# A change to a kernel

A Trainium2 kernel in raw Bass. Each change is traced through the code before it is run; then its result is given, and at the end why.

## The inputs

From the reference program:

~~~python
D_MODEL = 1024
BATCH = 1
SEQ = 1024
DEPTH = 1
DEC_BATCH = 8
DEC_SEQ = 1
PAST_LEN = 2048
PAGE_SIZE = 128
HEAD_DIM = 64
NSA_HEADS = 8
NSA_GROUPS = 2
HPG = NSA_HEADS // NSA_GROUPS
ROT_DIM = HEAD_DIM // 4
ROPE_THETA = 500000.0
CMP_BLK = 32
CMP_STRIDE = 16
CMP_HID = HEAD_DIM
SLC_BLK = 64
N_SEL = 16
WINDOW = 512
Q_BLK = 128
HG_HEADS = 4
HG_FDIM = 128
HG_IDIM = 128
HG_CHUNK = 64
D_FF = 2816
CONV_W = 3
EPS = 1e-6
NEG = -1e30
NSA_WIDTH = NSA_HEADS * HEAD_DIM
KV_WIDTH = NSA_GROUPS * HEAD_DIM
HG_FWIDTH = HG_HEADS * HG_FDIM
HG_IWIDTH = HG_HEADS * HG_IDIM
IN_SPLITS = (NSA_WIDTH, KV_WIDTH, KV_WIDTH, KV_WIDTH, KV_WIDTH, KV_WIDTH, KV_WIDTH, 3 * NSA_HEADS,
             HG_FWIDTH, HG_FWIDTH, HG_IWIDTH, HG_IWIDTH, D_MODEL, D_MODEL)
N_IN = sum(IN_SPLITS)
kernel_name = 'nsa_hgrn2_gated_hybrid_step'
~~~

The reference program's inputs, by name, type and shape:

~~~text
x_prompt: float32 [1, 1024, 1024]
x_sample: float32 [8, 1, 1024]
cache_cmp_k: float32 [1, 160, 128, 2, 64]
cache_cmp_v: float32 [1, 160, 128, 2, 64]
cache_slc_k: float32 [1, 160, 128, 2, 64]
cache_slc_v: float32 [1, 160, 128, 2, 64]
cache_win_k: float32 [1, 8, 512, 2, 64]
cache_win_v: float32 [1, 8, 512, 2, 64]
state_hgrn: float32 [1, 8, 4, 128, 128]
state_ffn_conv: float32 [1, 8, 2, 2816]
page_table: int32 [8, 16]
c_prompt: float32 [1, 1024]
c_sample: float32 [8, 1024]
ada_w: float32 [1, 1024, 6144]
ada_b: float32 [1, 6144]
norm_attn: float32 [1, 1024]
norm_ffn: float32 [1, 1024]
w_in: float32 [1, 1024, 5400]
q_gain: float32 [1, 64]
k_gain: float32 [1, 3, 64]
cmp_w1: float32 [1, 2, 2048, 64]
cmp_w2: float32 [1, 2, 64, 64]
cmp_pe: float32 [1, 2, 32, 64]
hg_lb: float32 [2, 512]
hg_norm: float32 [1, 128]
w_br_nsa: float32 [1, 512, 1024]
w_br_hg: float32 [1, 512, 1024]
w_out: float32 [1, 1024, 1024]
w_up: float32 [1, 1024, 5632]
conv_w: float32 [1, 3, 2816]
conv_b: float32 [1, 2816]
w_down: float32 [1, 2816, 1024]
~~~

## The kernel

This version passes the check below. Parts that the changes do not touch are left out, as marked.

~~~python
import math
import numpy as np
import concourse.bass as bass
import concourse.mybir as mybir
F32 = mybir.dt.float32
F32R = mybir.dt.float32r
BF16 = mybir.dt.bfloat16
I32 = mybir.dt.int32
U32 = mybir.dt.uint32
U8 = mybir.dt.uint8
ALU = mybir.AluOpType
ACT = mybir.ActivationFunctionType
AX = mybir.AxisListType
P = 128
D = 1024
KT = D // P
SEQ = 1024
NB = 8
TOK = SEQ + NB
TT = SEQ // P
CH = TOK // 3
HD = 64
NH = 8
NG = 2
HPG = NH // NG
CMP_STRIDE = 16
NSUB_P = SEQ // CMP_STRIDE
NC_P = NSUB_P - 1
# ... lines 29 to 36 left out
NS_S = PAST // SLC + 1
WIN = 512
HGH = 4
DFF = 2816
FT = DFF // P
EPS = 1e-6
X3 = 4128
# ... lines 44 to 48 left out
class Core:
    pass
class Unit:
    def __init__(self, kind, t, h, lo, n, last):
        self.kind, self.t, self.h, self.lo, self.n, self.last = kind, t, h, lo, n, last
# ... lines 54 to 57 left out
        self.sem, self.base, self.n, self.per = sem, 0, 0, None
    def link(self, eng, ins):
        self.n += 1
        ins.then_inc(self.sem, 1)
        eng.wait_ge(self.sem, self.base + self.n)
    def enter(self, i, per):
        self.before = self.base + self.n
# ... lines 65 to 71 left out
    add = np.zeros((P, 2, P), np.float32)
# ... lines 73 to 106 left out
def allocate(nc):
# ... lines 108 to 122 left out
    s.ring, s.ring_short = region("ring", 8192)
    s.work, s.work_short = region("work", 25904)
    s.ident = sb("ident", [P, P], F32)
    s.identb = sb("identb", [P, P], BF16)
    s.ones = sb("ones", [P, P], F32)
    s.add = sb("add", [P, 2, P], BF16)
# ... lines 129 to 138 left out
    s.psall = nc.alloc_psum_tensor("psall", [P, 8 * 512], F32)
    s.ps = [s.psall[:, 512 * i:512 * (i + 1)] for i in range(8)]
    s.stage_sems = []
    def sem(name):
        s.stage_sems.append(nc.alloc_semaphore(name))
        return s.stage_sems[-1]
    s.sem = sem
# ... lines 146 to 148 left out
    s.oN = view(s.work, 0, 4, TOK)
    s.oH = view(s.work, 4128, 4, TOK)
    s.qT = view(s.work, 8256, 4, TOK)
    s.ksT = view(s.work, 12384, TOK)
    s.kwT = view(s.work, 13416, TOK)
    s.vkv = view(s.work, 14448, TT + 1, 2, P)
    s.vhi = view(s.work, 16752, TT + 1, 512)
    s.gates = view(s.work, 21360, TT + 1, 24)
    s.kcT = view(s.work, 21576, NB + 1, P)
    s.vc = view(s.work, 22728, NB + 1, P)
    return s
def wait(eng, sem, value):
    if not isinstance(value, int) or value > 0:
        eng.wait_ge(sem, value)
def recycle(nc, s):
    nc.clear_and_free_semaphores(s.stage_sems)
    nc.all_engine_barrier()
    s.stage_sems.clear()
def view(t, start, *shape):
    n = 1
    for x in shape:
        n *= x
# ... lines 171 to 177 stand in the diff
def high(eng, hi, src):
    return eng.tensor_copy(hi, src)
def low(eng, lo, src, hi):
    return eng.tensor_tensor(lo, src, hi, ALU.subtract)
def product(pe, out, w, x, first, last):
    pe.matmul(out, w[0], x[0], start=first, stop=False)
    pe.matmul(out, w[0], x[1], start=False, stop=False)
    return pe.matmul(out, w[1], x[0], start=False, stop=last)
class Norm:
    def __init__(self, s, name, A, shift, t, lo, sq, logs, rstd, part, banks):
        self.s, self.A, self.shift, self.t, self.lo = s, A, shift, t, lo
        self.sq, self.logs, self.rstd, self.part, self.banks = sq, logs, rstd, part, banks
        self.squared, self.summed, self.rstd_ready = (s.sem(f"{name}_{x}") for x in ("squared", "summed", "rstd"))
        self.scaled, self.hi_ready, self.ready = (s.sem(f"{name}_{x}") for x in ("scaled", "hi", "ready"))
    def square(self, act, k):
        wait(act, self.summed, k - 1)
        act.activation(self.sq[k % 2], self.s.xT[:, k, :], ACT.Square).then_inc(self.squared, 1)
    def sum(self, pe, k):
        pe.wait_ge(self.squared, k + 1)
        for c in range(3):
            last = pe.matmul(self.s.ps[self.banks[c]][:, 0:CH], self.s.ones[:, :], self.sq[k % 2][:, c * CH:(c + 1) * CH],
                             start=(k == 0), stop=(k == KT - 1))
        last.then_inc(self.summed, 1)
    def root(self, act):
        s = self.s
        act.wait_ge(self.summed, KT)
        for c in range(3):
            last = act.activation(self.logs[:, c * CH:(c + 1) * CH], s.ps[self.banks[c]][:, 0:CH], ACT.Ln,
                                  bias=s.eps[:, 0:1], scale=1.0 / D)
        s.act_chain.link(act, last)
        act.activation(self.rstd, self.logs, ACT.Exp, scale=-0.5).then_inc(self.rstd_ready, 1)
        act.wait_ge(self.rstd_ready, 1)
    def take_high(self, act):
        s = self.s
        for k in range(KT):
            act.wait_ge(self.scaled, k + 1)
            act.activation(s.hT[:, k, 0:SEQ], self.t[:, k, 0:SEQ], ACT.Identity,
                           bias=s.mod[:, self.shift + k, 0:1]).then_inc(self.hi_ready, 1)
    def scale_and_take_low(self, v):
        s, ch, t = self.s, self.s.dve_chain, self.t
        dec = slice(SEQ, TOK)
        part = self.part
        ch.link(v, v.tensor_tensor(part, s.xT[:, :, dec], self.A[:, :, 1:NB + 1], ALU.mult))
# ... lines 221 to 224 left out
        def take_low(k):
            v.wait_ge(self.hi_ready, k + 1)
            v.scalar_tensor_tensor(out=self.lo[:, k, 0:SEQ], in0=t[:, k, 0:SEQ], scalar=s.mod[:, self.shift + k, 0:1],
                                   in1=s.hT[:, k, 0:SEQ], op0=ALU.add, op1=ALU.subtract).then_inc(self.ready, 1)
# ... lines 229 to 234 left out
def stage_modulation(nc, s, T, norm, projections):
    x_tm = view(s.work, 0, TT + 1, D)
    rows = view(s.work, 9216, P)
# ... lines 238 to 250 left out
    with nc.Block() as block:
        @block.sync
        def _(sp):
            sp.dma_start(s.ident[:, :], T["c_ident"]).then_inc(c_in, 16)
            sp.dma_start(c_tm[0:1, :], T["c_prompt"]).then_inc(c_in, 16)
            sp.dma_start(c_tm[1:NB + 1, :], T["c_sample"]).then_inc(c_in, 16)
            for n in range(PANELS):
                wait(sp, panel_used, n - 3)
# ... lines 259 to 267 left out
        def _(act):
            act.dma_start(rows[0:48, :], T["ada_b"][0].rearrange("(r p) -> r p", p=P)).then_inc(x_in, 16)
            act.dma_start(rows[48:56, :], T["norm_attn"][0].rearrange("(r p) -> r p", p=P)).then_inc(x_in, 16)
            act.dma_start(rows[56:64, :], T["norm_ffn"][0].rearrange("(r p) -> r p", p=P)).then_inc(x_in, 16)
            act.dma_start(rows[64:72, :], T["hg_lb"].rearrange("a (r p) -> (a r) p", p=P)).then_inc(x_in, 16)
            act.dma_start(rows[72:73, :], T["hg_norm"]).then_inc(x_in, 16)
# ... lines 274 to 282 left out
            for g in range(1, NGRP, 2):
                t, half = g // 2, g % 2
# ... lines 285 to 295 left out
        def _(pe):
# ... lines 297 to 314 left out
            for g in range(NGRP):
                t, half = g // 2, g % 2
# ... lines 317 to 338 left out
        def _(v):
# ... lines 340 to 353 left out
            for g in range(0, NGRP, 2):
                t, half = g // 2, g % 2
# ... lines 356 to 368 left out
    ch = s.dve_chain
# ... lines 370 to 375 left out
        self.raw = [view(home[g % 2], 4096, KT, w) for g, (_, w) in enumerate(self.groups)]
        self.hi, self.lo = ([short[g % 2](at, KT, w) for g, (_, w) in enumerate(self.groups)] for at in (0, 4096))
# ... lines 378 to 389 left out
def stage_token_major(nc, s, T, weights, norm):
    groups, raw, w_hi, w_lo, w_loaded = weights.groups, weights.raw, weights.hi, weights.lo, weights.loaded
# ... lines 392 to 403 left out
    normed, turned, turn_read = s.sem("t_normed"), s.sem("t_turned"), s.sem("t_turn_read")
# ... lines 405 to 407 left out
    with nc.Block() as block:
# ... lines 409 to 448 left out
            def turn(u):
                g, t = u // NT, u % NT
                if u < 0 or g > 2:
                    return
                n = rows_of(t)
                pe.wait_ge(normed, u + 1)
                if u >= 2:
                    pe.wait_ge(turn_read, u - 1)
                out = s.ps[6 + u % 2]
                if g == 0:
                    for j in range(HPG):
                        last = pe.transpose(out[:, j * P:j * P + n], qn[u % 3][0:n, j * P:(j + 1) * P],
                                            s.ident[0:n, 0:n])
                else:
                    at = 256 if g == 1 else 0
                    last = pe.transpose(out[:, 0:n], qn[u % 3][0:n, at:at + P], s.ident[0:n, 0:n])
                last.then_inc(turned, 1)
# ... lines 466 to 543 left out
        def _(v):
# ... lines 545 to 551 left out
            for u in range(3 * NT):
# ... lines 553 to 558 left out
                if g == 0:
                    kinds, heads, gain, out = NG, HPG, 0, qn[u % 3]
                elif g == 1:
                    kinds, heads, gain, out = 2, NG, 1, qn[u % 3]
                else:
                    kinds, heads, gain, out = 1, NG, 3, qn[u % 3]
# ... lines 565 to 572 left out
                shape = (n, kinds, heads, HD)
# ... lines 574 to 601 left out
def stage_compress(nc, s, T):
    rows = [view(s.ring, 2048 * a, CMP_STRIDE, P) for a in range(2)]
    pairs = [view(s.ring, 4096 + 2048 * a, NG, 8, P) for a in range(2)]
# ... lines 605 to 618 left out
    turned, mixed, made = s.sem("c_turned"), s.sem("c_mixed"), s.sem("c_made")
# ... lines 620 to 644 left out
    with nc.Block() as block:
        @block.sync
        def _(sp):
# ... lines 648 to 657 left out
            for a, src in enumerate((T["p_ck"], T["p_cv"])):
                sp.dma_start(rows[a][0:NSUB_P].rearrange("p t c -> p (t c)"),
                             src[0, 0].rearrange("(n t) g d -> n (t g d)", t=CMP_STRIDE)).then_inc(prompt_in[a], 16)
        @block.gpsimd
        def _(pool):
            pool.wait_ge(idx_ready, 1)
            for b in range(NB):
                for a, src in enumerate((T["cache_cmp_k"], T["cache_cmp_v"])):
                    pool.wait_ge(turned, 4 * (2 * b + a) + 4)
# ... lines 667 to 671 left out
        def _(pe):
            pe.wait_ge(small, 160)
            pe.transpose(s.ps[6][:, 0:32], pe_rows[0:32, :], s.ident[0:32, 0:32]).then_inc(pe_terms, 1)
# ... lines 675 to 682 left out
            def turn(q, a, n):
                pe.wait_ge(*((prompt_in[a], 16) if isinstance(q, int) and q == 0 else (rows_in[a], 16 * q)))
                for bank in range(4):
                    wait(pe, evac_a if bank % 2 else evac_v, 2 * (2 * q + a - 1) + bank // 2 + 1)
                    for j in range(4):
                        last = pe.transpose(s.ps[bank][:, j * P:j * P + n], rows[a][0:n, 4 * bank + j, :],
                                            s.ident[0:n, 0:n])
                    last.then_inc(turned, 1)
            def mix(q, a, n):
                pe.wait_ge(evac_a, 2 * (2 * q + a) + 2)
                pe.wait_ge(evac_v, 2 * (2 * q + a) + 2)
                wait(pe, summed, 2 * q + a - 1)
# ... lines 695 to 698 left out
            def make(q, a, n):
                m = n - 1
                pe.wait_ge(gelu, 2 * q + a + 1)
                wait(pe, placed, 2 * q + a - 1)
# ... lines 703 to 711 left out
        def evacuate(eng, copy, done, banks):
            def run(q, a, n):
                wait(eng, mixed, 2 * q + a - 1)
                for bank in banks:
                    eng.wait_ge(turned, 4 * (2 * q + a) + bank + 1)
                    src = view(s.ps[bank], 0, 2, 2, P)
# ... lines 718 to 724 left out
        def _(act):
            act.wait_ge(pe_terms, 1)
            def lift_gelu(q, a, n):
                m = n - 1
                act.wait_ge(mixed, 2 * q + a + 1)
                wait(act, summed, 2 * q + a - 1)
                src = view(s.ps[4 + a], 0, NG, P)
                act.activation(lifted[a][0:HD, :, 0:m], src[HD:P, :, 1:n], ACT.Identity,
                               bias=pe_h[0:HD, a:a + 1]).then_inc(lift, 1)
                act.wait_ge(summed, 2 * q + a + 1)
                wait(act, made, 2 * q + a - 1)
                act.activation(act_h[a][0:HD, :, 0:m], hid[a][0:HD, :, 0:m], ACT.Gelu_apprx_tanh).then_inc(gelu, 1)
            act.wait_ge(pe_read, 2)
            pipeline(act, evacuate(act, lambda o, i: act.activation(o, i, ACT.Copy), evac_a, (1, 3)), lift_gelu, nothing)
        @block.vector
        def _(v):
# ... lines 741 to 746 left out
            v.tensor_copy(view(s.work, X3 + 256, 32), s.ps[6][:, 0:32]).then_inc(pe_read, 1)
            v.wait_ge(pe_terms, 2)
            v.tensor_copy(pe_h[0:HD, :], s.ps[7][0:HD, 0:2]).then_inc(pe_read, 1)
            def add(q, a, n):
                m = n - 1
                v.wait_ge(lift, 2 * q + a + 1)
                wait(v, gelu, 2 * q + a - 1)
                src = view(s.ps[4 + a], 0, NG, P)
                v.tensor_tensor(hid[a][0:HD, :, 0:m], src[0:HD, :, 0:m], lifted[a][0:HD, :, 0:m],
                                ALU.add).then_inc(summed, 1)
            def place(q, a, n):
                m = n - 1
                v.wait_ge(made, 2 * q + a + 1)
                if a == 0:
                    keys = s.kcT.rearrange("p q n -> p (q n)")
                    for g in range(NG):
                        half = slice(g * HD, (g + 1) * HD)
                        last = v.tensor_copy(keys[half, bass.ds(q * P, m)], s.ps[6][half, g * P:g * P + m])
                else:
                    values = s.vc.rearrange("p q n -> p (q n)")
                    last = v.tensor_copy(values[0:m, bass.ds(q * P, P)], s.ps[7][0:m, 0:P])
# ... lines 768 to 822 stand in the diff
            sp.dma_start(cmp_add_f, T["c_cmp_add"]).then_inc(masks_in, 16)
# ... lines 824 to 999 stand in the diff
    buf = [view(s.ring, 2048 * i, 16, P) for i in range(BUFS)]
    of = [(b + 2) % BUFS for b in range(NB)]
    win_keys = [view(s.ring, 512 * b, 4, P) for b in range(NB)]
    win_vals = [view(s.ring, 4096 + 512 * b, 4, P) for b in range(NB)]
    keysT = [view(s.work, 8256 + 2048 * i, 16, P) for i in range(2)]
    win_keysT = [view(s.work, 8256 + 512 * b, 4, P) for b in range(NB)]
    scT = view(s.work, 12384, 16, ROWS)
    prT = view(s.work, 13408, 16, ROWS)
    win_scT, win_prT = view(s.work, 15544, 4, ROWS), view(s.work, 15800, 4, ROWS)
    rows = view(s.work, X3, 2048)[0:ROWS]
    Y = X3 + 2048
    qbd = view(s.work, Y, ROWS)
    knew = view(s.work, Y + 64, 2, NB)
    gate = view(s.work, Y + 80, 3)[0:ROWS]
    own = view(s.work, Y + 88, NB)[0:ROWS]
    over = view(s.work, Y + 96, NS_S)
# ... lines 1016 to 1020 left out
    grp = view(s.work, Y + 448, NB * NG)
# ... lines 1022 to 1031 left out
    turned, evac_v, evac_a = s.sem("d_turned"), s.sem("d_evac_v"), s.sem("d_evac_a")
# ... lines 1033 to 1036 left out
    o_rows = view(s.work, X3, NB, P)[0:NH]
    O = s.psall[0:NH, 6 * 512:8 * 512].rearrange("p (b c) -> p b c", c=P)
    with nc.Block() as block:
        @block.sync
        def _(sp):
            for b in range(NB):
                sp.dma_start(win_keys[b], T["cache_win_k"][0, b].rearrange("(p t) g d -> p t (g d)", t=4)).then_inc(wk_in, 16)
            sp.dma_start(gate, T["gate_rows"].rearrange("b (h c) -> (b h) c", c=3)).then_inc(small, 16)
# ... lines 1045 to 1051 left out
        def _(pool):
            def gather(src, b):
                pool.indirect_dma_start(
                    out=buf[of[b]].rearrange("p t c -> p (t c)"), out_offset=None,
                    in_=src[0].rearrange("n (j t) g d -> (n j) (t g d)", t=CMP_STRIDE),
                    in_offset=bass.IndirectOffsetOnAxis(ap=s.gidx[:, b:b + 1], axis=0)).then_inc(buf_in[of[b]], 16)
            for b in range(NB):
                if b >= 2:
                    pool.wait_ge(turned, 4 * (b - 1))
                gather(T["cache_slc_k"], b)
            for b in range(NB):
                if b < BUFS:
                    pool.wait_ge(turned, NB + 4 * (b + BUFS + 1))
# ... lines 1065 to 1068 left out
        def _(pe):
# ... lines 1070 to 1076 left out
            def turn_keys(src, chunks, first):
                for c in range(chunks):
                    for k in range(4):
                        last = pe.transpose(s.ps[(first + c) % 4][:, k * P:(k + 1) * P], src[:, 4 * c + k, :], s.ident[:, :])
                    last.then_inc(turned, 1)
# ... lines 1082 to 1120 left out
            steps = (compressed_rows, compressed_weights, importance, window_rows, window_weights)
# ... lines 1122 to 1155 left out
            head = lambda w, b: w[:, b * NH:(b + 1) * NH]
# ... lines 1157 to 1187 left out
        def _(act):
            ch = s.act_chain
            exps = [0]
# ... lines 1191 to 1197 left out
            copy = lambda o, i: act.activation(o, i, ACT.Copy)
# ... lines 1199 to 1324 left out
    raw = [view(s.ring, 2048 * i + 1024, KT, P) for i in range(2)]
# ... lines 1326 to 1331 left out
    X = [view(s.work, 21360 + 1024 * i, SEQ) for i in range(2)]
    AT = view(s.work, 23408, TT, P)
    kdT = view(s.work, 24432, TT, P)
    o_tm = view(s.work, 21360 + 1024, TT, P)
    masks = view(s.work, 25456, 256).bitcast(U8).rearrange("p (l n) -> p l n", l=8)
    st = view(s.work, 25712, 192)
    lb, om, e2, most = (st[:, 4 * i:4 * i + 4] for i in (0, 1, 2, 4))
    dec, dec_d, ssq, rstd, lnv = (st[:, 24 + 8 * i:32 + 8 * i] for i in range(5))
    od, sqd, lnd, rstd_d, part = (st[:, 64 + 8 * i:72 + 8 * i] for i in range(5))
# ... lines 1341 to 1345 left out
    diff, exped, x_ready = s.sem("g_diff"), s.sem("g_exped"), s.sem("g_x_ready")
# ... lines 1347 to 1637 left out
        self.raw = [view(t, at + 2048, 2, KT, P) for t, at in ((s.ring, 0), (s.work, 16512))]
        self.hi, self.lo = ([short(at + o, 2, KT, P) for short, at in ((s.ring_short, 0), (s.work_short, 16512))]
                            for o in (0, 2048))
# ... lines 1641 to 1643 left out
        for branch, c in enumerate((C_GA, C_GB)):
# ... lines 1645 to 1649 left out
    raw, w_hi, w_lo, loaded = gate_weights.raw, gate_weights.hi, gate_weights.lo, gate_weights.loaded
# ... lines 1651 to 1653 left out
    part = view(s.work, 23696, TOK)
# ... lines 1655 to 1769 left out
    raw = [view(s.ring, 2048 * i + 1024, KT, P) for i in range(2)]
    w_hi, w_lo = ([s.ring_short(2048 * i + at, KT, P) for i in range(2)] for at in (0, 1024))
    part = view(s.ring, 4096, NB)
# ... lines 1773 to 1859 left out
        self.raw = [view(s.ring, 4096 * f + 2048, 2, KT, P) for f in range(2)]
        self.split = [[s.ring_short(4096 * f + 2048 * i, 2, KT, P) for i in range(2)] for f in range(2)]
        self.rows = view(s.work, 19208, DFF)
# ... lines 1863 to 1866 left out
        for part in range(2):
# ... lines 1868 to 1875 left out
    hi, lo = s.hT, s.work_short(0, KT, TOK)
# ... lines 1877 to 1883 left out
    rows = up_weights.rows
# ... lines 1885 to 1892 left out
    buf_out, turned, copied, out = s.sem("f_buf_out"), s.sem("f_turned"), s.sem("f_copied"), s.sem("f_out")
# ... lines 1894 to 1896 left out
    def groups(eng, body, per=None, ch=None):
# ... lines 1898 to 2127 left out
    turned, done = s.sem("o_turned"), [s.sem("o_done_v"), s.sem("o_done_a")]
# ... lines 2129 to 2203 left out
    for name, shape in _OUTS:
# ... lines 2205 to 2215 left out
~~~

## The check

Each version is built for the chip and then run in the instruction-level simulator with its race detector on. The run must end, and the outputs must be finite and agree with the reference within bounds. A version can fail by a data race, a semaphore race, a deadlock, NaN or inf, wrong values, a read of memory that it has not written, or a refusal by the build. The simulator fills memory that was never written with NaN and refuses most reads of bytes that still belong to an earlier tile. The race detector takes semaphore waits and drains, with what follows from them, as order. Queue order serves between TensorE's matmuls and transposes, except in the row-tile case below; on another engine it does not order a compute instruction's write after an earlier compute instruction's read, whatever the distance. It also counts as data races, when nothing orders them, two engines on one PSUM bank and 32-partition quadrant, reads included; two matmuls from different row tiles of one tiling mode into one bank and quadrant; and two Pool instructions in which different Q7 cores both read or both write the same 16 partitions, the cores being counted from each operand's start partition. A wait on an engine's compute instruction covers its earlier compute instructions. Most reads of SBUF or PSUM bytes last written under another tensor's name are refused, padding included.

## Change 1, to the kernel above

~~~diff
--- before.py
+++ after.py
@@ -171,7 +171,7 @@
     v = t[:, start:start + n]
     if len(shape) == 1:
         return v
-    names = "abcd"[:len(shape)]
+    names = "abcdef"[:len(shape)]
     return v.rearrange(f"p ({' '.join(names)}) -> p {' '.join(names)}", **dict(zip(names, shape)))
 def bc(ap, shape):
     return ap.to_broadcast(list(shape))
@@ -768,55 +768,89 @@
                 last.then_inc(placed, 1)
             pipeline(v, evacuate(v, v.tensor_copy, evac_v, (0, 2)), add, place)
 def stage_prompt_attention(nc, s, T):
-    prob = [view(s.ring, 1024 * i, 1024) for i in range(2)]
-    probT = [view(s.ring, 2048 + 1024 * i, 1024) for i in range(2)]
-    o_tm = [view(s.ring, 4096 + 512 * i, 512) for i in range(2)]
-    part = view(s.ring, 5120, 512)
-    top = view(s.ring, 5632, 2, 8)
-    total = view(s.ring, 5648, 4, 8)
-    coef = view(s.ring, 5680, 8)
+    PROB = 6656
+    prob = view(s.ring, 0, PROB)
+    cmp_prob = view(s.ring, PROB, NH, HD)
+    kx = [s.ring_short(PROB + 512, SEQ), s.work_short(24136, SEQ)]
+    ka = [s.work_short(12384, SEQ), s.work_short(13416, SEQ)]
+    k_raw = [s.ksT, s.kwT]
+    split_T = [[s.work_short(1024 * i + 512 * part, 512) for part in range(2)] for i in range(3)]
+    cmp_mul = view(s.work, 3072, TT, HD)
+    o_low = view(s.work, 3584, 512)
+    HALF = TT // 2
+    values = [s.work_short(at, HALF, 2, NG, 2, HD) for at in (X3, 14448)]
+    v_late = view(s.work, 0, HALF, 2, P)
+    q_split = [[s.work_short(6176 + 1024 * i + 512 * part, HPG, P) for part in range(2)] for i in range(2)]
     cmp_add = view(s.work, 23880, 256).bitcast(BF16).rearrange("p (t n) -> p t n", t=TT)
-    cmp_add_f = view(s.ring, 6144, TT, HD)
-    cmp_mul = view(s.ring, 6656, TT, HD)
+    cmp_add_f = view(s.ring, 0, TT, HD)
+    vc_short = s.work_short(25160, NG, 2, HD)
+    top = view(s.work, 25416, 4)
+    total = view(s.work, 25420, 4, HPG)
+    recip = view(s.work, 25436, 4, HPG)
+    cmp_top = view(s.work, 25452, NH)
+    cmp_total = view(s.work, 25460, NH)
+    k_rounded = s.ring_short(2048, 2, SEQ)
     score = [s.psall[:, 1024 * i:1024 * (i + 1)] for i in range(2)]
     turn_ps = [s.ps[4], s.ps[5]]
     out_ps = [s.ps[6], s.ps[7]]
     masks_in, mask_cast, window_out = s.sem("a_masks"), s.sem("a_mask_cast"), s.sem("a_window_out")
-    scored, maxed, exped, masked = s.sem("a_scored"), s.sem("a_maxed"), s.sem("a_exped"), s.sem("a_masked")
-    turned, pv, combined = s.sem("a_turned"), s.sem("a_pv"), s.sem("a_combined")
-    moved = [s.sem("a_moved_v"), s.sem("a_moved_a")]
-    units = []
+    v_high, v_low, v_copied, k_round, k_low_a, k_split = (
+        s.sem(f"a_{n}") for n in ("v_high", "v_low", "v_copied", "k_round", "k_low_a", "k_split"))
+    vc_high, vc_split = s.sem("a_vc_high"), s.sem("a_vc_split")
+    q_high_p, q_high_a, q_low_p, q_low_v = (s.sem(f"a_{n}") for n in ("q_high_p", "q_high_a", "q_low_p", "q_low_v"))
+    scored, maxed, exped, inverted, normed = (s.sem(f"a_{n}") for n in ("scored", "maxed", "exped", "inverted", "normed"))
+    cmp_masked, cmp_inverted, cmp_normed = s.sem("a_cmp_masked"), s.sem("a_cmp_inverted"), s.sem("a_cmp_normed")
+    turned, high_done, low_done, pv = s.sem("a_turned"), s.sem("a_high"), s.sem("a_low"), s.sem("a_pv")
+    o_half, o_done, o_moved = s.sem("a_o_half"), s.sem("a_o_done"), s.sem("a_o_moved")
+    units, tiles, items = [], [], []
+    at = 0
     for t in range(TT):
-        units.append(Unit(kind=0, t=t, h=0, lo=0, n=TT // 2, last=True))
-        for kind in (1, 2):
-            for h in range(NH):
-                lo = 0 if kind == 1 else max(0, t - WIN // P)
-                units.append(Unit(kind=kind, t=t, h=h, lo=lo, n=t + 1 - lo, last=h == NH - 1))
-        if t:
-            units.insert(len(units) - 8, Unit(kind=3, t=t - 1, h=0, lo=0, n=4, last=False))
-    units.append(Unit(kind=3, t=TT - 1, h=0, lo=0, n=4, last=False))
-    chunk = real = 0
-    for u in units:
-        u.chunks = []
-        width = 8 if u.kind == 0 else u.n
-        for c0 in range(0, width, 4):
-            u.chunks.append((chunk, c0, min(4, width - c0)))
-            chunk += 1
-        u.branch = 3 * u.t + u.kind
-        if u.kind < 3:
-            u.i = real
-            real += 1
-    scored_units = [u for u in units if u.kind < 3]
-    def done_chunks(c):
-        return c // 2 + 1
-    def steps():
-        ahead = 2
-        for u in units:
-            nxt = None
-            if u.kind < 3:
-                nxt = scored_units[ahead] if ahead < len(scored_units) else None
-                ahead += 1
-            yield u, nxt
+        for g in range(NG):
+            for kind in (1, 2):
+                u = Core()
+                u.t, u.g, u.kind, u.pair = t, g, kind, 2 * t + g
+                u.lo = 0 if kind == 1 else max(0, t - WIN // P)
+                u.n = t + 1 - u.lo
+                u.index, u.first = len(units), len(tiles)
+                keys = ([None] if kind == 2 else []) + list(range(u.lo, t + 1))
+                for c in keys:
+                    tiles.append((u, c))
+                u.last = len(tiles) - 1
+                size = HPG * u.n * P
+                at = 0 if at + size > PROB else at
+                u.at, u.end = at, at + size
+                at += size
+                u.freed = max([w.last + 1 for w in units if w.at < u.end and u.at < w.end], default=0)
+                u.items = ([("cmp", u, 0)] if kind == 2 and g == 0 else []) + [("head", u, j) for j in range(HPG)]
+                items += u.items
+                units.append(u)
+    number = {(kind, u.index, j): i for i, (kind, u, j) in enumerate(items)}
+    pair_items = [max(number[x[0], x[1].index, x[2]] for u in units if u.pair == p for x in u.items) for p in range(2 * TT)]
+    pair_first = [min(u.first for u in units if u.pair == p) for p in range(2 * TT)]
+    pair_last = [max(u.last for u in units if u.pair == p) for p in range(2 * TT)]
+    heads_before = [sum(k == "head" for k, _, _ in items[:i]) for i in range(len(items) + 1)]
+    plan = []
+    AHEAD = 7
+    nxt = q_next = 0
+    def issue():
+        nonlocal nxt, q_next
+        kind, u, j = items[nxt]
+        while q_next < 2 * TT and q_next <= u.pair + 1 and (q_next < 2 or pair_items[q_next - 2] < nxt):
+            plan.append(("queries", q_next))
+            q_next += 1
+        plan.append(("score", nxt))
+        nxt += 1
+    for i, (u, c) in enumerate(tiles):
+        while nxt < len(items) and items[nxt][1].index <= u.index:
+            issue()
+        for _ in range(2):
+            if nxt < len(items) and items[nxt][1].first <= i + AHEAD and items[nxt][1].freed <= i:
+                issue()
+        plan.append(("tile", i))
+    def place(u):
+        return 512 - P * ((u.n + 1) // 2) if u.n > 4 else 0
+    def probability(u, j):
+        return prob[:, u.at + j * u.n * P:u.at + (j + 1) * u.n * P]
     with nc.Block() as block:
         @block.sync
         def _(sp):
@@ -824,176 +858,285 @@
             sp.dma_start(cmp_mul, T["c_cmp_mul"]).then_inc(masks_in, 16)
         @block.gpsimd
         def _(pool):
+            for kind in range(2):
+                pool.tensor_copy(kx[kind][HD:P, :], k_raw[kind][HD:P, 0:SEQ]).then_inc(k_round, 1)
+                pool.tensor_copy(k_rounded[0:HD, kind, :], k_raw[kind][0:HD, 0:SEQ]).then_inc(k_round, 1)
+            def queries(p):
+                g, cols, buf = p % 2, slice(p // 2 * P, (p // 2 + 1) * P), q_split[p % 2]
+                half = slice(g * HD, (g + 1) * HD)
+                if p >= 2:
+                    pool.wait_ge(scored, pair_items[p - 2] + 1)
+                pool.tensor_copy(buf[0][half], s.qT[half, :, cols]).then_inc(q_high_p, 1)
+                pool.wait_ge(q_high_p, p + 1)
+                pool.tensor_tensor(buf[1][half], s.qT[half, :, cols], buf[0][half], ALU.subtract).then_inc(q_low_p, 1)
+            def normalise(i):
+                kind, u, j = items[i]
+                if kind == "cmp":
+                    pool.wait_ge(exped, i + 1)
+                    pool.tensor_tensor(cmp_prob, cmp_prob, bc(cmp_mul[:, u.t, :].unsqueeze(1), (P, NH, HD)),
+                                       ALU.mult).then_inc(cmp_masked, 1)
+                    pool.wait_ge(cmp_inverted, u.t + 1)
+                    pool.tensor_tensor(cmp_prob, cmp_prob, bc(cmp_total.unsqueeze(2), (P, NH, HD)),
+                                       ALU.mult).then_inc(cmp_normed, 1)
+                    return
+                column = (u.g * HPG + j) * 3 + u.kind
+                pool.wait_ge(inverted, heads_before[i] + 1)
+                p = probability(u, j)
+                pool.tensor_scalar(p, p, recip[:, u.index % 4, j:j + 1], s.gates[:, u.t, column:column + 1],
+                                   ALU.mult, ALU.mult).then_inc(normed, 1)
+            queries(0)
+            queries(1)
+            for part, raw in enumerate((s.vkv[:, 0:HALF], v_late)):
+                pool.wait_ge(v_high, part + 1)
+                heads = raw.rearrange("p c k (g d) -> p (c k) g d", g=NG)
+                packed = values[part].rearrange("p c k g x d -> p (c k) g x d")
+                pool.tensor_tensor(packed[:, :, :, 0, :], heads, packed[:, :, :, 1, :], ALU.subtract).then_inc(v_low, 1)
             for new, old in ((T["s_wk"], T["cache_win_k"]), (T["s_wv"], T["cache_win_v"])):
                 pool.dma_start(new[0, :, 0:WIN - 1].rearrange("b t g d -> b (t g d)"),
                                old[0, :, 1:WIN].rearrange("b t g d -> b (t g d)")).then_inc(window_out, 16)
+            for what, i in plan:
+                if what == "queries" and i >= 2:
+                    queries(i)
+                elif what == "score":
+                    normalise(i)
+            pool.wait_ge(o_done, 2 * TT)
+            pool.tensor_copy(s.oN[:, 3, 0:SEQ], s.qT[:, 3, 0:SEQ]).then_inc(o_moved, 1)
+            pool.wait_ge(o_moved, 1)
             pool.wait_ge(window_out, 32)
         @block.tensor
         def _(pe):
-            def scores(u):
-                wait(pe, exped, u.i - 1)
-                ps = score[u.i % 2]
-                if u.kind == 0:
+            def scores(i):
+                kind, u, j = items[i]
+                wait(pe, exped, i - 1)
+                ps, cols = score[i % 2], slice(u.t * P, (u.t + 1) * P)
+                if kind == "cmp":
                     for g in range(NG):
                         pe.matmul(ps[:, 512 * g:512 * g + 256], s.identb[:, :],
                                   bc(cmp_add[:, u.t, :].unsqueeze(1), (P, HPG, HD)), start=True, stop=False)
+                    for h in range(HPG):
+                        for g in range(NG):
+                            last = pe.matmul(ps[:, 512 * g + h * HD:512 * g + h * HD + NC_P],
+                                             s.qT[g * HD:(g + 1) * HD, h, cols],
+                                             s.kcT[g * HD:(g + 1) * HD, 0, 0:NC_P], start=False, stop=(h == HPG - 1))
+                    last.then_inc(scored, 1)
+                    return
+                pe.wait_ge(q_low_p, u.pair + 1)
+                pe.wait_ge(q_low_v, u.pair + 1)
+                keys = (kx if u.g else ka)[u.kind - 1]
+                q_hi, q_lo = (part[:, j, :] for part in q_split[u.pair % 2])
+                begin = place(u)
+                for c0, c1 in ((0, u.n),) if u.n <= 4 else ((0, (u.n + 1) // 2), ((u.n + 1) // 2, u.n)):
+                    diag, far = c1 == u.n, u.kind == 2 and u.t >= WIN // P and c0 == 0
+                    out = ps[:, begin + c0 * P:begin + c1 * P]
+                    moving = keys[:, (u.lo + c0) * P:(u.lo + c1) * P]
+                    pe.matmul(out, q_hi, moving, start=True, stop=False)
+                    last = pe.matmul(out, q_lo, moving, start=False, stop=not (diag or far))
+                    if far:
+                        last = pe.matmul(ps[:, begin:begin + P], s.identb[:, :], s.add[:, 1, :], start=False, stop=not diag)
+                    if diag:
+                        last = pe.matmul(ps[:, begin + (u.n - 1) * P:begin + u.n * P], s.identb[:, :], s.add[:, 0, :],
+                                         start=False, stop=True)
+                last.then_inc(scored, 1)
+            def turn(i):
+                u, c = tiles[i]
+                if i == u.first:
+                    pe.wait_ge(normed, HPG * (u.index + 1))
+                wait(pe, low_done, i - 1)
+                if c is None:
+                    pe.wait_ge(cmp_normed, u.t + 1)
                     for j in range(HPG):
-                        for g in range(NG):
-                            last = pe.matmul(ps[:, 512 * g + j * HD:512 * g + j * HD + NC_P],
-                                             s.qT[g * HD:(g + 1) * HD, j, u.t * P:(u.t + 1) * P],
-                                             s.kcT[g * HD:(g + 1) * HD, 0, 0:NC_P], start=False,
-                                             stop=(j == HPG - 1))
+                        last = pe.transpose(turn_ps[i % 2][0:NC_P, j * P:(j + 1) * P],
+                                            cmp_prob[:, u.g * HPG + j, 0:NC_P], s.ident[:, :])
                 else:
-                    g, j = u.h // HPG, u.h % HPG
-                    keys = s.ksT if u.kind == 1 else s.kwT
-                    for c0 in range(0, u.n, 4):
-                        c1 = min(u.n, c0 + 4)
-                        diag = c1 == u.n
-                        far = u.kind == 2 and u.t >= WIN // P and c0 == 0
-                        last = pe.matmul(ps[:, c0 * P:c1 * P], s.qT[g * HD:(g + 1) * HD, j, u.t * P:(u.t + 1) * P],
-                                         keys[g * HD:(g + 1) * HD, (u.lo + c0) * P:(u.lo + c1) * P],
-                                         start=True, stop=not (diag or far))
-                        if far:
-                            last = pe.matmul(ps[:, 0:P], s.identb[:, :], s.add[:, 1, :], start=False, stop=not diag)
-                        if diag:
-                            last = pe.matmul(ps[:, (u.n - 1) * P:u.n * P], s.identb[:, :], s.add[:, 0, :],
-                                             start=False, stop=True)
-                last.then_inc(scored, 1)
+                    for j in range(HPG):
+                        last = pe.transpose(turn_ps[i % 2][:, j * P:(j + 1) * P],
+                                            probability(u, j)[:, (c - u.lo) * P:(c - u.lo + 1) * P], s.ident[:, :])
+                last.then_inc(turned, 1)
+            def weigh(i):
+                u, c = tiles[i]
+                pe.wait_ge(low_done, i + 1)
+                if i == pair_first[u.pair]:
+                    wait(pe, o_done, u.pair - 1)
+                rows = NC_P if c is None else P
+                if c is None:
+                    pe.wait_ge(vc_split, 1)
+                    kept = vc_short[0:NC_P, u.g].rearrange("p x d -> p (x d)")
+                else:
+                    pe.wait_ge(v_low, c // HALF + 1)
+                    kept = values[c // HALF][:, c % HALF, u.kind - 1, u.g].rearrange("p x d -> p (x d)")
+                for part in range(2):
+                    last = pe.matmul(out_ps[u.pair % 2], kept, split_T[i % 3][part][0:rows],
+                                     start=(i == pair_first[u.pair] and part == 0),
+                                     stop=(i == pair_last[u.pair] and part == 1))
+                last.then_inc(pv, 1)
             pe.wait_ge(mask_cast, 1)
-            scores(scored_units[0])
-            scores(scored_units[1])
-            for u, nxt in steps():
-                if u.kind == 3:
-                    pe.wait_ge(combined, 3 * u.t + 3)
-                elif u.kind == 0:
-                    pe.wait_ge(masked, u.t + 1)
-                else:
-                    pe.wait_ge(exped, u.i + 1)
-                for c, c0, n in u.chunks:
-                    wait(pe, moved[c % 2], done_chunks(c) - 1)
-                    out = turn_ps[c % 2]
-                    for k in range(n):
-                        if u.kind == 0:
-                            h = c0 + k
-                            last = pe.transpose(out[0:NC_P, k * P:(k + 1) * P], prob[u.i % 2][:, h * HD:h * HD + NC_P],
-                                                s.ident[:, :])
-                        else:
-                            src = o_tm[u.t % 2] if u.kind == 3 else prob[u.i % 2]
-                            last = pe.transpose(out[:, k * P:(k + 1) * P], src[:, (c0 + k) * P:(c0 + k + 1) * P],
-                                                s.ident[:, :])
-                    last.then_inc(turned, 1)
-                if nxt:
-                    scores(nxt)
-                if u.kind == 3:
-                    continue
-                for c, c0, n in u.chunks:
-                    pe.wait_ge(moved[c % 2], done_chunks(c))
-                out = out_ps[u.branch % 2]
-                if u.h == 0:
-                    wait(pe, combined, u.branch - 1)
-                if u.kind == 0:
-                    for h in range(NH):
-                        g = h // HPG
-                        last = pe.matmul(out[:, h * HD:(h + 1) * HD], probT[u.i % 2][0:NC_P, h * P:(h + 1) * P],
-                                         s.vc[0:NC_P, 0, g * HD:(g + 1) * HD], start=True, stop=True)
-                else:
-                    g = u.h // HPG
-                    for k in range(u.n):
-                        last = pe.matmul(out[:, u.h * HD:(u.h + 1) * HD], probT[u.i % 2][:, k * P:(k + 1) * P],
-                                         s.vkv[:, u.lo + k, u.kind - 1, g * HD:(g + 1) * HD],
-                                         start=(k == 0), stop=(k == u.n - 1))
-                last.then_inc(pv, 1)
-        def copy_chunks(eng, copy, which, u):
-            for c, c0, n in u.chunks:
-                if c % 2 != which:
-                    continue
-                eng.wait_ge(turned, c + 1)
-                if u.kind == 3:
-                    copy(s.oN[:, :, u.t * P:(u.t + 1) * P], view(turn_ps[which], 0, 4, P)).then_inc(moved[which], 1)
-                    continue
-                wait(eng, pv, u.i - 1)
-                rows = NC_P if u.kind == 0 else P
-                copy(probT[u.i % 2][0:rows, c0 * P:(c0 + n) * P],
-                     turn_ps[which][0:rows, 0:n * P]).then_inc(moved[which], 1)
+            pe.wait_ge(k_split, 4)
+            for what, i in plan:
+                if what == "score":
+                    scores(i)
+                elif what == "tile":
+                    turn(i)
+                    if i >= 2:
+                        weigh(i - 2)
+            weigh(len(tiles) - 2)
+            weigh(len(tiles) - 1)
         @block.scalar
         def _(act):
-            def exps(u):
-                act.wait_ge(maxed, u.i + 1)
-                if u.kind == 0:
-                    act.activation(prob[u.i % 2][:, 0:512], prob[u.i % 2][:, 0:512], ACT.Exp).then_inc(exped, 1)
-                else:
-                    before = [w for w in scored_units if w.i == u.i - 2]
-                    if before:
-                        act.wait_ge(turned, before[0].chunks[-1][0] + 1)
-                    act.activation(prob[u.i % 2][:, 0:u.n * P], score[u.i % 2][:, 0:u.n * P], ACT.Exp,
-                                   bias=top[:, u.i % 2, 0:1],
-                                   accum_out=total[:, u.branch % 4, u.h:u.h + 1]).then_inc(exped, 1)
-            exps(scored_units[0])
-            exps(scored_units[1])
-            for u, nxt in steps():
-                copy_chunks(act, lambda o, i: act.activation(o, i, ACT.Copy), 1, u)
-                if nxt:
-                    exps(nxt)
+            def queries(p):
+                g, cols, buf = p % 2, slice(p // 2 * P, (p // 2 + 1) * P), q_split[p % 2]
+                half, other = slice(g * HD, (g + 1) * HD), slice((1 - g) * HD, (2 - g) * HD)
+                if p >= 2:
+                    act.wait_ge(scored, pair_items[p - 2] + 1)
+                act.activation(buf[0][other], s.qT[half, :, cols], ACT.Copy).then_inc(q_high_a, 1)
+            def exponent(i):
+                kind, u, j = items[i]
+                act.wait_ge(maxed, i + 1)
+                if kind == "cmp":
+                    flat = cmp_prob.rearrange("p h n -> p (h n)")
+                    act.activation(flat, flat, ACT.Exp).then_inc(exped, 1)
+                    return
+                wait(act, turned, u.freed)
+                if u.index >= 4:
+                    act.wait_ge(inverted, HPG * (u.index - 4) + j + 1)
+                begin = place(u)
+                act.activation(probability(u, j), score[i % 2][:, begin:begin + u.n * P], ACT.Exp, bias=top[:, i % 4:i % 4 + 1],
+                               accum_out=total[:, u.index % 4, j:j + 1]).then_inc(exped, 1)
+            def high_part(i):
+                u, c = tiles[i]
+                rows = NC_P if c is None else P
+                act.wait_ge(turned, i + 1)
+                wait(act, pv, i - 2)
+                act.activation(split_T[i % 3][0][0:rows], turn_ps[i % 2][0:rows, :], ACT.Copy).then_inc(high_done, 1)
+            def lower_half(p):
+                act.wait_ge(pv, pair_last[p] + 1)
+                wait(act, o_done, p)
+                act.activation(o_low[0:HD], out_ps[p % 2][HD:P, :], ACT.Copy).then_inc(o_half, 1)
+            queries(0)
+            queries(1)
+            act.activation(vc_short[0:NC_P, :, 1, :], s.vc[0:NC_P, 0, :].rearrange("p (g d) -> p g d", g=NG),
+                           ACT.Copy).then_inc(vc_high, 1)
+            for kind in range(2):
+                act.wait_ge(k_low_a, kind + 1)
+                act.activation(ka[kind][0:HD, :], k_rounded[0:HD, kind, :], ACT.Copy).then_inc(k_split, 1)
+            act.activation(v_late, s.vkv[:, HALF:TT], ACT.Copy).then_inc(v_copied, 1)
+            for part, raw in enumerate((s.vkv[:, 0:HALF], v_late)):
+                act.wait_ge(v_copied, 1)
+                wait(act, v_low, part)
+                heads = raw.rearrange("p c k (g d) -> p (c k) g d", g=NG)
+                packed = values[part].rearrange("p c k g x d -> p (c k) g x d")
+                act.activation(packed[:, :, :, 1, :], heads, ACT.Copy).then_inc(v_high, 1)
+            act.wait_ge(mask_cast, 1)
+            act.wait_ge(v_low, 2)
+            waiting = []
+            for what, i in plan:
+                if what == "queries" and i >= 2:
+                    queries(i)
+                elif what == "score":
+                    if len(waiting) == 2:
+                        exponent(waiting.pop(0))
+                    waiting.append(i)
+                elif what == "tile":
+                    while waiting and items[waiting[0]][1].index <= tiles[i][0].index:
+                        exponent(waiting.pop(0))
+                    high_part(i)
+                    while waiting:
+                        exponent(waiting.pop(0))
+                    if i >= 2 and i - 2 in pair_last:
+                        lower_half(pair_last.index(i - 2))
+            lower_half(2 * TT - 1)
+            act.wait_ge(o_done, 2 * TT)
+            act.activation(s.oN[:, 2, 0:SEQ], s.qT[:, 2, 0:SEQ], ACT.Copy).then_inc(o_moved, 1)
+            act.wait_ge(o_moved, 1)
         @block.vector
         def _(v):
             ch = s.dve_chain
-            def maxima(u):
-                v.wait_ge(scored, u.i + 1)
-                ps, pr = score[u.i % 2], prob[u.i % 2]
-                wait(v, exped, u.i - 1)
-                if u.kind:
-                    v.tensor_reduce(top[:, u.i % 2, 0:1], ps[:, 0:u.n * P], AX.X, ALU.max,
+            def queries(p):
+                g, cols, buf = p % 2, slice(p // 2 * P, (p // 2 + 1) * P), q_split[p % 2]
+                half, other = slice(g * HD, (g + 1) * HD), slice((1 - g) * HD, (2 - g) * HD)
+                v.wait_ge(q_high_p, p + 1)
+                if p >= 2:
+                    v.wait_ge(scored, pair_items[p - 2] + 1)
+                v.tensor_tensor(buf[1][other], s.qT[half, :, cols], buf[0][half], ALU.subtract).then_inc(q_low_v, 1)
+            def maximum(i):
+                kind, u, j = items[i]
+                v.wait_ge(scored, i + 1)
+                wait(v, exped, i - 3)
+                if kind == "head":
+                    begin = place(u)
+                    v.tensor_reduce(top[:, i % 4:i % 4 + 1], score[i % 2][:, begin:begin + u.n * P], AX.X, ALU.max,
                                     negate=True).then_inc(maxed, 1)
                     return
-                before = [w for w in scored_units if w.i == u.i - 2]
-                if before:
-                    v.wait_ge(turned, before[0].chunks[-1][0] + 1)
-                by_group = lambda x: x.rearrange("p (g j n) -> p g j n", g=NG, n=HD)
-                heads = ps.rearrange("p (g j n) -> p g j n", g=NG, n=HD)[:, :, 0:HPG]
-                most = top[:, u.i % 2, :].rearrange("p (g j) -> p g j", g=NG)
+                if u.t:
+                    old = units[u.index - 2]
+                    v.wait_ge(turned, old.first + 1)
+                heads = score[i % 2].rearrange("p (g j n) -> p g j n", g=NG, n=HD)[:, :, 0:HPG]
+                most = cmp_top.rearrange("p (g j) -> p g j", g=NG)
                 ch.link(v, v.tensor_reduce(most, heads, AX.X, ALU.max))
-                v.tensor_tensor(by_group(pr[:, 0:512]), heads, bc(most.unsqueeze(3), (P, NG, HPG, HD)),
-                                ALU.subtract).then_inc(maxed, 1)
-                v.wait_ge(exped, u.i + 1)
-                e = pr[:, 0:512].rearrange("p (h n) -> p h n", h=NH)
-                ch.link(v, v.tensor_tensor(e, e, bc(cmp_mul[:, u.t, :].unsqueeze(1), (P, NH, HD)), ALU.mult))
-                ch.link(v, v.tensor_reduce(total[:, u.branch % 4, :], e, AX.X, ALU.add))
-                v.tensor_scalar(total[:, u.branch % 4, :], total[:, u.branch % 4, :], 1e-30, None,
-                                ALU.max).then_inc(masked, 1)
-            def combine(u):
-                v.wait_ge(pv, u.i + 1)
-                ch.link(v, v.reciprocal(coef, total[:, u.branch % 4, :]))
-                gate = s.gates[:, u.t, :].rearrange("p (h c) -> p h c", c=3)[:, :, u.kind]
-                ch.link(v, v.tensor_tensor(coef, coef, gate, ALU.mult))
-                src = out_ps[u.branch % 2].rearrange("p (g j d) -> p g j d", g=NG, d=HD)
-                pairs = lambda x: x.rearrange("p (j g d) -> p g j d", g=NG, d=HD)
-                by = bc(coef.rearrange("p (g j) -> p g j", g=NG).unsqueeze(3), (P, NG, HPG, HD))
-                if u.kind == 0:
-                    if u.t >= 2:
-                        old = [w for w in units if w.kind == 3 and w.t == u.t - 2][0]
-                        v.wait_ge(turned, old.chunks[-1][0] + 1)
-                    v.tensor_tensor(pairs(o_tm[u.t % 2]), src, by, ALU.mult).then_inc(combined, 1)
-                else:
-                    v.wait_ge(combined, u.branch)
-                    ch.link(v, v.tensor_tensor(pairs(part), src, by, ALU.mult))
-                    v.tensor_tensor(o_tm[u.t % 2], o_tm[u.t % 2], part, ALU.add).then_inc(combined, 1)
+                v.tensor_tensor(cmp_prob.rearrange("p (g j) n -> p g j n", g=NG), heads,
+                                bc(most.unsqueeze(3), (P, NG, HPG, HD)), ALU.subtract).then_inc(maxed, 1)
+            def invert(i):
+                kind, u, j = items[i]
+                if kind == "head":
+                    v.wait_ge(exped, i + 1)
+                    if u.index >= 4:
+                        v.wait_ge(normed, HPG * (u.index - 4) + j + 1)
+                    v.reciprocal(recip[:, u.index % 4, j:j + 1], total[:, u.index % 4, j:j + 1]).then_inc(inverted, 1)
+                    return
+                v.wait_ge(cmp_masked, u.t + 1)
+                wait(v, cmp_normed, u.t)
+                gate = s.gates[:, u.t, :].rearrange("p (h c) -> p h c", c=3)[:, :, 0]
+                ch.link(v, v.tensor_reduce(cmp_total, cmp_prob, AX.X, ALU.add))
+                ch.link(v, v.tensor_scalar(cmp_total, cmp_total, 1e-30, None, ALU.max))
+                ch.link(v, v.reciprocal(cmp_total, cmp_total))
+                v.tensor_tensor(cmp_total, cmp_total, gate, ALU.mult).then_inc(cmp_inverted, 1)
+            def low_part(i):
+                u, c = tiles[i]
+                rows = NC_P if c is None else P
+                v.wait_ge(high_done, i + 1)
+                hi, lo = (x[0:rows] for x in split_T[i % 3])
+                v.tensor_tensor(lo, turn_ps[i % 2][0:rows, :], hi, ALU.subtract).then_inc(low_done, 1)
+            def gather(p):
+                g, cols = p % 2, slice(p // 2 * P, (p // 2 + 1) * P)
+                v.wait_ge(o_half, p + 1)
+                v.tensor_tensor(s.qT[g * HD:(g + 1) * HD, :, cols], view(out_ps[p % 2], 0, HPG, P)[0:HD],
+                                o_low[0:HD].rearrange("p (j n) -> p j n", j=HPG), ALU.add).then_inc(o_done, 1)
+            for kind in range(2):
+                v.wait_ge(k_round, 2 * kind + 1)
+                v.tensor_tensor(kx[kind][0:HD, :], k_raw[kind][HD:P, 0:SEQ], kx[kind][HD:P, :],
+                                ALU.subtract).then_inc(k_split, 1)
+                v.wait_ge(k_round, 2 * kind + 2)
+                v.wait_ge(k_split, kind + 1)
+                v.tensor_tensor(ka[kind][HD:P, :], k_raw[kind][0:HD, 0:SEQ], k_rounded[0:HD, kind, :],
+                                ALU.subtract).then_inc(k_low_a, 1)
+            queries(0)
+            queries(1)
             v.wait_ge(masks_in, 32)
             v.tensor_copy(cmp_add, cmp_add_f).then_inc(mask_cast, 1)
-            maxima(scored_units[0])
-            maxima(scored_units[1])
-            pending = None
-            for u, nxt in steps():
-                copy_chunks(v, v.tensor_copy, 0, u)
-                if nxt:
-                    maxima(nxt)
-                if pending:
-                    combine(pending)
-                    pending = None
-                if u.last:
-                    pending = u
-                    if u.kind == 2 and u.t == TT - 1:
-                        combine(u)
-                        pending = None
+            v.wait_ge(vc_high, 1)
+            v.tensor_tensor(vc_short[0:NC_P, :, 0, :], s.vc[0:NC_P, 0, :].rearrange("p (g d) -> p g d", g=NG),
+                            vc_short[0:NC_P, :, 1, :], ALU.subtract).then_inc(vc_split, 1)
+            waiting = []
+            for what, i in plan:
+                if what == "queries" and i >= 2:
+                    queries(i)
+                elif what == "score":
+                    maximum(i)
+                    waiting.append(i)
+                elif what == "tile":
+                    mine = [w for w in waiting if items[w][1].index <= tiles[i][0].index]
+                    waiting = [w for w in waiting if w not in mine]
+                    for w in mine:
+                        invert(w)
+                    low_part(i)
+                    for w in waiting:
+                        invert(w)
+                    waiting = []
+                    if i >= 2 and i - 2 in pair_last:
+                        gather(pair_last.index(i - 2))
+            gather(2 * TT - 1)
+            v.wait_ge(o_done, 2 * TT)
+            v.tensor_copy(s.oN[:, 0:2, 0:SEQ], s.qT[:, 0:2, 0:SEQ]).then_inc(o_moved, 1)
+            v.wait_ge(o_moved, 1)
 def stage_decode_attention(nc, s, T):
     ROWS = NB * NH
     BUFS = 4
~~~

### Trace

1. Hunks in order.
- `view`: `names` grows from "abcd" to "abcdef".
- Stage layout: `prob` becomes ring words 0 to 6656, with `cmp_prob` and `kx[0]` after it. `ka[0]`/`ka[1]` are bf16 views at work 12384 and 13416. New `split_T`, `values`, `v_late`, `q_split`, `vc_short` and small statistics; about thirty semaphores.
- Plan: units per (t, g, kind), tiles, items and an issue plan.
- Pool: rounds K, splits Q and V, normalises, moves head row 3.
- PE: split scores, transposes on banks 4/5, outputs on banks 6/7.
- ScalarE: high parts, exponentials, lower half, moves row 2.
- VectorE: low parts, maxima, reciprocals, gather, moves rows 0 and 1.

2. `view` names. `values` has shape (HALF, 2, NG, 2, HD), five dims, so four letters would have been too few. Six letters suffice, and older shapes of up to four keep their names. No effect on them.

3. Aliasing of K. `s.ksT = view(s.work, 12384, TOK)` and `ka[0] = s.work_short(12384, SEQ)`: 1024 bf16 take 512 words, so `ka[0]` lies over the first half of raw `ksT`. `ka[1]` at 13416 lies over `kwT` in the same way. Every write of `ka[kind]` must therefore follow every read of raw K on the same partitions.
Lower partitions: `ka[kind][0:HD]` is written by ScalarE after `act.wait_ge(k_low_a, kind + 1)`. That count comes from the VectorE subtract that reads `k_raw[kind][0:HD]`, and that subtract follows Pool's `k_round` 2·kind+2. Those reads are ordered.
Upper partitions: VectorE writes `ka[kind][HD:P]`. Earlier readers of `k_raw[kind][HD:P]` are Pool's copy (`k_round` 2·kind+1, waited on) and VectorE's own subtract into `kx[kind][0:HD]`. The second is a same-engine write after read, which queue order does not cover on VectorE. It rests on `v.wait_ge(k_split, kind + 1)`.

4. Does that wait name one increment? Increments of `k_split`: VectorE's `kx[0]` subtract (V0), VectorE's `kx[1]` subtract (V1), ScalarE's copy into `ka[0]` (A0), ScalarE's copy into `ka[1]` (A1).
Trip kind=0: V0 is issued, then the wait for 1. A0 needs `k_low_a` 1, which comes only after that wait. Only V0 can meet it, so this trip is sound.
Trip kind=1: the subtract that makes `k_low_a` 1 completes, and ScalarE may start A0. VectorE waits for `k_round` 3, which Pool alone produces, and issues V1, then waits for `k_round` 4 and for `k_split` 2. V0 has already given 1. The second increment may be V1 or A0. Nothing orders A0 with V1: ScalarE waits on `k_low_a` only and VectorE waits on nothing that follows A0.
If A0 arrives first, the wait passes with V1 still unfinished, and the next instruction writes `ka[1][HD:P]` over `k_raw[1][HD:P]`, which V1 reads. So the wait does not prove what it stands for. Its two possible increments come from two engines, and the protected bytes overlap. This is a genuine ambiguity.

5. Is there another order between V1 and that write? `v.wait_ge(k_round, 4)` is Pool's. No chain link sits between them. The Trainium skill's page on VectorE says the pipeline flush is a start-to-start gap and not a data-visibility fence. Nothing closes it.

6. The same pattern at the end: `o_moved` is incremented by Pool, ScalarE and VectorE, and each then waits `o_moved` ≥ 1. Any of the three increments can meet any of the three waits. Pool waits for 1 after its own copy but can be released by ScalarE's. A second wait that different increments can meet, later in time.

7. V split. `values[1]` at 14448 covers raw `vkv[:, 0:4]` (1024 words). ScalarE's part 1 write waits `v_low` ≥ 1, which follows Pool's read of part 0 and, through `v_high` 1, ScalarE's own read. Part 1 reads `v_late`, copied earlier and waited on by `v_copied`. `v_late` at work 0 to 1024 is later `split_T[0]`, and `act.wait_ge(v_low, 2)` precedes that. Closed.

8. Ring reuse. `cmp_add_f` at ring 0 is read by the cast, and ScalarE waits `mask_cast` before exponentials overwrite it. `k_rounded` is read by ScalarE and by VectorE; scores come after `pe.wait_ge(k_split, 4)`, all four increments, and exponentials follow `maxed`. That total wait is unambiguous.

9. Operand rules. The VectorE subtracts with two SBUF inputs start both at the same partition: `k_raw[HD:P]` with `kx[HD:P]`, `qT[half]` with `buf[0][half]`. `gather` has one PSUM input and one SBUF input at partition 0. Pool touches no PSUM operand. Nothing is refused here on the printed lines.

10. Deadlock at the start. Pool's K rounding needs nothing in the block. `queries(0)` and `queries(1)` wait on its own `q_high_p`. VectorE's K subtracts need `k_round`; ScalarE then needs `k_low_a`, and gives `v_copied` and `v_high`; Pool answers with `v_low`. No cycle.
First trips of the plan: items 0 to 3 (unit 0) are issued, with `score` two slots deep; ScalarE drains the oldest exponent once two wait. `maximum(2)` needs `scored` 3, which needs `exped` 1, and ScalarE gives that on reaching score 2 without needing `inverted`. Unit indices below 4 skip the reuse waits. The run reaches these points.
A middle trip: unit 4, head 0 needs `inverted` 1, given long before by unit 0. Last trip: `gather(15)` needs `o_half` 16 from `lower_half(15)`, which needs `pv` of the final tile.

11. PSUM. The `turn_ps` reads are chained: `turned`, ScalarE's `high_done`, VectorE's `low_done`, then PE at i−1. For `out_ps`, ScalarE reads after `pv`, VectorE after `o_half`, and PE starts pair p after `o_done` p−1. For `score`, VectorE reads before ScalarE, and PE waits for `exped`. These handoffs hold.

12. Weighing. The ambiguity at `k_split` ≥ 2 is met at the start of the stage and does not depend on data; `o_moved` repeats it at the end. A data race on `k_raw[1]` is the consequence when A0 wins, but the fault sits first in the wait itself, and a semaphore check should report it. Wrong values would depend on timing. The forecast is a semaphore race, with a data race second.

Verdict before the run: it fails with a semaphore race (chance of passing: 10 in 100).

### Result

The version failed with a semaphore race.

~~~text
SemaphoreRace: DVE (I-7229) waits for semaphore $167 a_k_split >= 2, which can be met by DVE (I-7226) (incremented it to 2) and also by Activation (I-6208) (incremented it to 3): on hardware the wait may pass after either.
~~~

## Trying a fix

Step 4 found it: I-7229 is `v.wait_ge(k_split, kind + 1)` at 2, met by VectorE's I-7226 or ScalarE's I-6208. VectorE needs its own semaphore. Step 6's `o_moved` is mended too, by waits that count all three increments. Additionally, Pool's odd `queries` start at partition 64, unordered against full-width instructions on other Q7 cores.

~~~diff
--- before.py
+++ after.py
@@ -798,4 +798,5 @@
         s.sem(f"a_{n}") for n in ("v_high", "v_low", "v_copied", "k_round", "k_low_a", "k_split"))
     vc_high, vc_split = s.sem("a_vc_high"), s.sem("a_vc_split")
+    k_lifted = s.sem("a_k_lifted")
     q_high_p, q_high_a, q_low_p, q_low_v = (s.sem(f"a_{n}") for n in ("q_high_p", "q_high_a", "q_low_p", "q_low_v"))
     scored, maxed, exped, inverted, normed = (s.sem(f"a_{n}") for n in ("scored", "maxed", "exped", "inverted", "normed"))
@@ -867,7 +868,9 @@
                 if p >= 2:
                     pool.wait_ge(scored, pair_items[p - 2] + 1)
+                    pool.wait_ge(normed, heads_before[pair_items[p - 2] + 1])
                 pool.tensor_copy(buf[0][half], s.qT[half, :, cols]).then_inc(q_high_p, 1)
                 pool.wait_ge(q_high_p, p + 1)
                 pool.tensor_tensor(buf[1][half], s.qT[half, :, cols], buf[0][half], ALU.subtract).then_inc(q_low_p, 1)
+                pool.wait_ge(q_low_p, p + 1)
             def normalise(i):
                 kind, u, j = items[i]
@@ -902,5 +905,5 @@
             pool.wait_ge(o_done, 2 * TT)
             pool.tensor_copy(s.oN[:, 3, 0:SEQ], s.qT[:, 3, 0:SEQ]).then_inc(o_moved, 1)
-            pool.wait_ge(o_moved, 1)
+            pool.wait_ge(o_moved, 3)
             pool.wait_ge(window_out, 32)
         @block.tensor
@@ -971,5 +974,6 @@
                 last.then_inc(pv, 1)
             pe.wait_ge(mask_cast, 1)
-            pe.wait_ge(k_split, 4)
+            pe.wait_ge(k_lifted, 2)
+            pe.wait_ge(k_split, 2)
             for what, i in plan:
                 if what == "score":
@@ -1047,5 +1051,5 @@
             act.wait_ge(o_done, 2 * TT)
             act.activation(s.oN[:, 2, 0:SEQ], s.qT[:, 2, 0:SEQ], ACT.Copy).then_inc(o_moved, 1)
-            act.wait_ge(o_moved, 1)
+            act.wait_ge(o_moved, 3)
         @block.vector
         def _(v):
@@ -1104,7 +1108,7 @@
                 v.wait_ge(k_round, 2 * kind + 1)
                 v.tensor_tensor(kx[kind][0:HD, :], k_raw[kind][HD:P, 0:SEQ], kx[kind][HD:P, :],
-                                ALU.subtract).then_inc(k_split, 1)
+                                ALU.subtract).then_inc(k_lifted, 1)
                 v.wait_ge(k_round, 2 * kind + 2)
-                v.wait_ge(k_split, kind + 1)
+                v.wait_ge(k_lifted, kind + 1)
                 v.tensor_tensor(ka[kind][HD:P, :], k_raw[kind][0:HD, 0:SEQ], k_rounded[0:HD, kind, :],
                                 ALU.subtract).then_inc(k_low_a, 1)
@@ -1137,5 +1141,5 @@
             v.wait_ge(o_done, 2 * TT)
             v.tensor_copy(s.oN[:, 0:2, 0:SEQ], s.qT[:, 0:2, 0:SEQ]).then_inc(o_moved, 1)
-            v.wait_ge(o_moved, 1)
+            v.wait_ge(o_moved, 3)
 def stage_decode_attention(nc, s, T):
     ROWS = NB * NH
~~~

`k_lifted` has VectorE as its only source, and PE still counts two subtracts and two copies. The three `o_moved` waits count all three increments, each issued before its own engine waits. The Pool waits name only Pool's earlier work: `normed` reaches 8(p-1) before `queries(p)`, so no cycle arises. The risks are one more semaphore and a further fault, in order or in values, that the early stop hid. Chance of passing: 72 in 100.

The patched version deadlocked.

~~~text
DeadlockException: Deadlock detected!
simulate(): machine quiescent with 18 timeline(s) still parked — deadlock:
  Core 0: PL waits for DVE, DVE waits for PL.
  The program has branches, so an instruction said to be still to come may never run.
  Core 0: PL is stuck at I-3461 (TensorScalarPtr, kernel.py:888): a_inverted (Sem178) is 5 and must be >= 6. DVE I-7324 (Reciprocal, kernel.py:1087) would add 1, but comes 6 instructions after I-7315, where DVE is stuck; 122 more instructions would add to it
~~~

### A second try, on top of the first

The race is gone, and a deadlock that it hid now shows; the first patch did not make it, since Pool already ran `queries(2)` after `normalise(8)`. `AHEAD` lets scores run before tiles. VectorE's plan is scores 0 to 5, tile 0, scores 6 to 8, `queries(2)`, scores 9 and 10, tile 1. At tile 0 it inverts heads 0 to 3, the compressed item 4 and head 5, so `a_inverted` is 5. Pool's `normalise(6)`, I-3461, needs 6. VectorE, at I-7315, likely its `queries(2)`, awaits `q_high_p` 3, which Pool gives only after `normalise(8)`, while items 6 to 8 stay in VectorE's `waiting` until tile 1. VectorE must invert its waiting items before each later `queries`; this keeps Pool's buffer and core order unchanged.

~~~diff
--- before.py
+++ after.py
@@ -1123,4 +1123,7 @@
             for what, i in plan:
                 if what == "queries" and i >= 2:
+                    for w in waiting:
+                        invert(w)
+                    waiting = []
                     queries(i)
                 elif what == "score":
~~~

Items 6 to 8 are inverted before VectorE waits for Pool's `queries(2)`. Their maxima are already issued, and ScalarE reaches exponents 7 and 8 at scores 9 and 10 without a later VectorE result, so the new waits end. The order of inversions stays ascending, so the counts of `inverted` keep their meaning. The same holds at later pairs. The remaining risk is another hidden fault, such as a data race or values out of bounds. Chance of passing: 77 in 100.

The patched version passed the check.

The run confirms that the race on `a_k_split` and the deadlock are gone; the patched version was not run on a chip. The patch cures the race for the check. The `o_moved` and Pool-core hunks were never run alone, so neither is proven. Each `o_moved` wait now also holds for the other two engines, and even `queries` gain Pool waits they do not need. "VectorE must invert" is too strong: Pool's `queries(2)` could instead be issued before `normalise(6)` (not run), if its added wait for `normed` 8, which would then never end, counted only the five heads issued before it.

## Why change 1 failed

The message's rule decides the first fault: a wait must not be one that either of two unordered increments can meet. An increment that the wait did not count is safe when it is ordered after the wait, or after the increments that the wait counted. ScalarE's copy into `ka[0]` is ordered after neither. Before the change K was not split, so no write went over the raw keys and no such wait stood here.

The deadlock has its own rule: an in-order engine must not wait for another engine's result while the work which that result needs stands later in its own queue.

For the pair of step 4 a chip is probably unharmed (not run). In the model on the Trainium skill's VectorE page, a Vector instruction is held until earlier ones finish when an SBUF input's start quadrant differs from the last one read. The subtract reads from quadrant 2 and the next instruction from quadrant 0.

On a chip. Only the checker objects to this; by the code and the pages no harm to the result on a chip follows (not run).

The trace in hindsight. Step 4 decided it: "The second increment may be V1 or A0".

Step 1 "bf16 views" and step 3 "1024 bf16 take 512 words" are false by the layout; the lines that define `work_short` are left out. `kx[1]` at 24136 is followed by `vc_short` at 25160, so 1024 elements take 1024 words, and `ka[0]` covers the first 1024 of `ksT`'s 1032 words, not its "first half".

Step 7's "`vkv[:, 0:4]` (1024 words)" is false for the same reason: `values[1]` takes 2048 words and covers `vkv[:, 0:8]`. Both closures survive.

Step 5's "Nothing closes it" holds for the checker, but the skill's held model closes the chip side, and the fence it cites concerns read-after-write.

Step 6's second ambiguity, `o_moved`, is closed in the patched version, where each engine waits for all three increments. No message tests it.

Step 10 checks the start and then goes on to unit 4. It leaves out `queries(2)` between them, where the first patched version stopped, so that run never came to its middle and last trips.

To carry over. When a change lets two engines increment one semaphore, check each wait below the full total: if an unordered increment from the other engine can supply the count, the wait does not prove its own producer finished. When engines share one issue plan, also check that no engine waits for a result that needs work it has put off until later in its own queue.
